# A change to a kernel

A Trainium2 kernel in raw Bass. Each change is traced through the code before it is run; then its result is given, and at the end why.

## The inputs

From the reference program:

~~~python
D_MODEL = 1024
BATCH = 1
SEQ = 1024
DEPTH = 1
GRID_W = 64
CTX_LEN = 256
D_MIX = D_MODEL
F_WIDTH = D_MIX // 4
N_FGROUPS = 4
FGROUP_DIM = F_WIDTH // N_FGROUPS
SSD_WIDTH = D_MIX - F_WIDTH
SSD_HEAD_DIM = 64
SSD_HEADS = SSD_WIDTH // SSD_HEAD_DIM
SSD_GROUPS = 4
HEADS_PER_GROUP = SSD_HEADS // SSD_GROUPS
D_STATE = 128
BC_WIDTH = SSD_GROUPS * D_STATE
CONV_DIM = SSD_WIDTH + 2 * BC_WIDTH
D_CONV = 7
CHUNK = 128
XBC_OFF = F_WIDTH + SSD_WIDTH
IN_WIDTH = XBC_OFF + CONV_DIM + 2 * SSD_HEADS
D_FF = -(-8 * D_MODEL // (3 * 256)) * 256
N_MOD = 6
EPS = 1e-6
DEPTH_2 = 2
N_MIXERS = 2
N_ATTN_LAYERS = (DEPTH_2 + 1) // 2
N_POOL_LAYERS = DEPTH_2 // 2
N_HEADS = 16
QK_NOPE_DIM = 64
QK_ROPE_DIM = 32
V_HEAD_DIM = 64
Q_LORA_RANK = 256
KV_LORA_RANK = 128
ROPE_THETA = 10000.0
Q_BLOCK = 128
POOL_WINDOWS = (2, 4, 8, 16)
N_POOL_GROUPS = 4
POOL_GROUP_DIM = D_MODEL // N_POOL_GROUPS
N_EXPERT_GROUPS = 8
EXPERTS_PER_GROUP = 8
TOP_K_IN_GROUP = 2
D_EXPERT = 256
LN_EPS = 1e-5
def setup_inputs(seed=0):
    out = dict(first_inputs(seed))
    for name, value in second_inputs(seed + 1).items():
        if name != "x":
            out[name + "_2"] = value
    return out
def setup_inputs(seed=0):
    import zlib
    import numpy as np
    out = dict(_drawn_inputs(seed))
    spreads = {}
    factors = {'ctx': 3.363,
     'b_ada': 2.746,
     'conv_b': 6.462,
     'd_skip': 7.714,
     'mla_q_norm_2': 8.0,
     'mla_kv_norm_2': 8.0,
     'pool_b_2': 3.255,
     'moe_b_grp_2': 21.82,
     'moe_b_exp_2': 24.087}
    for name, (base, spread) in spreads.items():
        noise = np.random.default_rng([zlib.crc32(name.encode()), seed]).standard_normal(out[name].shape)
        drawn = base * np.exp(spread * noise) if base else spread * noise
        out[name] = __import__('jax').numpy.asarray(drawn.astype(out[name].dtype))
    for name, factor in factors.items():
        out[name] = (out[name] * factor).astype(out[name].dtype)
    return out
~~~

## The kernel

This version passes the check below. Parts that the changes do not touch are left out, as marked.

~~~python
from contextlib import ExitStack
import numpy as np
import concourse.bass as bass
from concourse import mybir
F32 = mybir.dt.float32
F32R = mybir.dt.float32r
I32 = mybir.dt.int32
U32 = mybir.dt.uint32
BF16 = mybir.dt.bfloat16
ALU = mybir.AluOpType
ACT = mybir.ActivationFunctionType
AX = mybir.AxisListType
ds = bass.ds
P = 128
L = 1024
D = 1024
LC = 256
NT = L // P
NTC = LC // P
KD = D // P
# ... lines 21 to 28 left out
NCV = CONV // P
# ... lines 30 to 40 left out
LINE = 512
AH = 16
QL, KVL, RD = 256, 128, 32
# ... lines 44 to 54 left out
GRANULES, PIECE = 3, 2048
# ... lines 56 to 59 left out
C_ID, C_UP, C_LO, C_SUP, C_NEG, C_IOTA, C_TOK, C_CB, C_SB, C_FREQ = 0, 128, 256, 384, 512, 640, 768, 784, 912, 1040
# ... lines 61 to 68 left out
COL_GSSD, COL_QN, COL_KVN, COL_CB, COL_LN = 32, 38, 40, 41, 41 + NCV
def constant_table():
    t = np.zeros((P, C_W), np.float32)
    i = np.arange(P)
    t[:, C_ID:C_ID + P] = np.eye(P)
# ... lines 74 to 105 left out
def dft_table():
    n = np.arange(L // 4)
    a = [2 * np.pi * (np.outer(n, 4 * n + r) % L) / L for r in CLASSES]
    t = np.stack([np.stack([np.cos(x), np.sin(x)], 1) for x in a])
    return t.reshape(4, 2, P, 2, L // 4).transpose(0, 2, 1, 3, 4).astype(np.float32)
def band_table():
    i = np.arange(P)
    t = np.zeros((P, len(WINS), 2 * P + 16), np.float32)
    for g, win in enumerate(WINS):
# ... lines 115 to 117 left out
        t[:, g, P:2 * P] = inside / np.minimum(i + 1, win)[None] - np.eye(P)
        t[:, g, 2 * P:] = (back + P < win)[:, 0:16] / win
    return t
def keep_busy(pe, K, bank, count):
    for _ in range(count):
        pe.matmul(K.ps[bank][:, :], K.cst[:, C_ID:C_ID + P], K.cst[:, 0:512], start=True, stop=True)
def modulation(nc, K, A):
    NTT = NT + NTC
# ... lines 126 to 133 stand in the diff
        modT = sb("modT", [P, 16, 2])
        small, rows_t, cols_ok, silu_ok = K.sem("small_in"), K.sem("rows_t"), K.sem("cols_ok"), K.sem("silu_ok")
        w_in = [K.sem(f"ada_w{k}") for k in range(KD)]
# ... lines 137 to 149 stand in the diff
                    v = A[name]
                    flat = v if len(v.shape) == 1 else v.rearrange("a n -> (a n)")
                    sp.dma_start(rows[at:at + n, :], flat.rearrange("(a p) -> a p", p=P)).then_inc(small, 16)
                    at += n
                sp.dma_start(rows[at:at + KD, :], A["ln_g_2"][0, 1].rearrange("(a p) -> a p", p=P)).then_inc(small, 16)
# ... lines 155 to 163 stand in the diff
                sp.dma_start(K.G1[:, :], A["g_post_mix"].to_broadcast([P, D])).then_inc(K.g_in, 16)
                sp.dma_start(K.G2[:, :], A["g_post_ffn"].to_broadcast([P, D])).then_inc(K.g_in, 16)
            @block.tensor
            def _(pe):
# ... lines 168 to 198 stand in the diff
                dve.tensor_copy(K.cols[:, :], K.ps[7][:, 0:NCOL]).then_inc(cols_ok, 1)
                dve.wait_ge(sq, NTT)
# ... lines 201 to 251 stand in the diff
    K.wu = flat[:, 6 * L:8 * L].rearrange("p (k n) -> p k n", k=KD)
    K.late = [flat[:, 10 * L:12 * L], flat[:, 12 * L:14 * L]]
    K.z_in, K.u_in, K.dt_in, K.g_in = (K.sem("pj_" + n) for n in ("z_in", "u_in", "dt_in", "g_in"))
def load_projection_weights(sp, K, A):
    w_dram = A["w_in"][0].rearrange("(k p) n -> p k n", p=P)
    sp.dma_start(K.wdt[:, :, :], w_dram[:, :, DT0:INW]).then_inc(K.dt_in, 16)
    for h in range(2):
# ... lines 259 to 261 left out
def projections(nc, K, A):
    w_dram = A["w_in"][0].rearrange("(k p) n -> p k n", p=P)
    XF, XFc, HT, HTc, ZT = K.XF, K.XFc, K.HT, K.HTc, K.ZT
    V = XF[:, 10:14, :].rearrange("p a b -> p (a b)").rearrange("p (t n) -> p t n", n=512)
    HH, HHc, HL, HLc = K.HH, K.HHc, K.HL, K.HLc
    ps = K.ps
    wz, wu, wdt = K.wz, K.wu, K.wdt[:, :, :]
    uT = XF[:, 8:10, :]
    NCTX = 5
    with ExitStack() as ctx:
        def sb(n, s, d=F32):
            return ctx.enter_context(nc.sbuf_tensor("pj_" + n, s, d))
        with nc.sbuf_tensor("pj_zh1", [P, KD, 256], F32R) as under:
            zh1 = under
        wbuf = sb("w", [P, 2, KD, P])
        with nc.sbuf_tensor("pj_zh0", [P, KD, 512], F32R) as under:
            zh = [under, zh1]
        with nc.sbuf_tensor("pj_uh", [P, KD, 256], F32R) as under:
            uh = under
        zl = K.XL[:, 0:6 * L].rearrange("p (k n) -> p k n", k=KD)
        ul = K.XL[:, 6 * L:8 * L].rearrange("p (k n) -> p k n", k=KD)
# ... lines 283 to 287 left out
        cb = K.cols[:, COL_CB:COL_CB + NCV]
        RW = ROW + 2 * HALF
        pad = [sb(f"pad{s}", [P, L // ROW, RW]) for s in range(2)]
        padc = [sb(f"padc{s}", [P, LC + 2 * HALF]) for s in range(2)]
        acc = [sb(f"acc{s}", [P, L // ROW, ROW]) for s in range(2)]
        with nc.sbuf_tensor("pj_dT", [P, 3 * P], F32) as turned:
            dT = turned[:, :]
# ... lines 295 to 301 left out
        mm = [K.sem(f"pj_mm{s}") for s in range(2)]
# ... lines 303 to 306 left out
        mod, bada = (acc[s][:, :, :].rearrange("p r n -> p (r n)") for s in range(2))
        b_in, l_mm, l_ev, l_tr, l_br, l_bv = (K.sem("pj_l" + n) for n in ("bin", "mm", "ev", "tr", "br", "bv"))
        l_in = [K.sem(f"pj_lin{s}") for s in range(2)]
        modT, l_ok, one = sb("modT", [P, 16]), K.sem("pj_lok"), sb("one", [P, P])
        ident = K.cst[:, C_ID:C_ID + P]
        GATES = [(K.G1, 0, 1, 0, 6), (K.G1, 1, 1, 1, 7), (K.G2, 0, 2, 2, 6), (K.G2, 1, 2, 3, 7)]
        with nc.Block() as block:
            @block.sync
            def _(sp):
# ... lines 316 to 323 left out
                for j in range(4):
                    for r in range(2):
                        at = 2048 * (r + 1) + 512 * j
                        sp.dma_start(bada[32 * j:32 * j + 1, r * 512:(r + 1) * 512], A["b_ada"][:, at:at + 512]).then_inc(b_in, 16)
# ... lines 328 to 348 left out
            def _(pe):
                for s in range(2):
                    pe.sem_inc(mm[s], 1)
# ... lines 352 to 396 left out
                for m in range(2):
                    cols = slice(m * P, (m + 1) * P)
# ... lines 399 to 528 left out
            def _(pool):
                pool.memset(dT, 0.0).then_inc(dt_zero, 1)
                pool.memset(one[:, :], 1.0).then_inc(zero, 1)
                for s in range(2):
                    pool.wait_ge(z_out[s], 16 * NT)
                    pool.memset(pad[s][:, :, :], 0.0)
                    last = pool.memset(padc[s][:, :], 0.0)
                last.then_inc(zero, 1)
            @block.vector
            def _(dve):
                def low_inputs(h, k):
                    dve.wait_ge(h_hi, h * KD + k + 1)
                    dve.wait_ge(dt_k, k + 1)
                    cols = slice(h * 512, (h + 1) * 512)
# ... lines 543 to 559 left out
                turned = ps[6][:, 0:3 * P].rearrange("p (u j n) -> p j u n", u=3, j=4)
# ... lines 561 to 567 left out
                for r in range(2):
                    dve.wait_ge(l_mm, KD * (r + 1))
                    for j in range(4):
                        q, cols = slice(32 * j, 32 * j + 1), slice(r * 512, (r + 1) * 512)
# ... lines 572 to 640 left out
def ssd(nc, K, A):
    XF, XFc, TOK, ps, cst = K.XF, K.XFc, K.TOK, K.ps, K.cst
    Y = XF[:, 0:6, :].rearrange("p a b -> p (a b)").rearrange("p (t n) -> p t n", n=SW)
    K.Y = Y
    ident = cst[:, C_ID:C_ID + P]
    xfc = XFc[:, :, :].rearrange("p a b -> p (a b)")
    NTT = NT + NTC
# ... lines 648 to 653 left out
        def sb(n, s, d=F32):
            return ctx.enter_context(nc.sbuf_tensor("sd_" + n, s, d))
# ... lines 656 to 683 left out
        K.v_back, K.z_back = K.sem("sd_vback"), K.sem("sd_zback")
# ... lines 685 to 939 left out
    Y, ZT, V, HT, X, ps = K.Y, K.ZT, K.V, K.HT, K.X, K.ps
    ident = K.cst[:, C_ID:C_ID + P]
# ... lines 942 to 944 left out
        def sb(n, s, d=F32):
            return ctx.enter_context(nc.sbuf_tensor("mo_" + n, s, d))
# ... lines 947 to 959 left out
        x_in = [K.sem(f"mo_x{s}") for s in range(2)]
        (wo_in, four, gat, sq, sqd, rt, inv, nrm, tr, eva, evv, f_ev, mm, cpy, sq2, var2, rt2, fin, addd) = (K.sem("mo_" + n) for n in (
            "woin", "four", "gat", "sq", "sqd", "rt", "inv", "nrm", "tr", "eva", "evv", "fev", "mm", "cpy", "sq2", "var2", "rt2", "fin", "addd"))
        K.x_out = [K.sem(f"mo_xout{t}") for t in range(NT)]
        with nc.Block() as block:
            @block.sync
            def _(sp):
                for n in range(NDFT):
                    sp.dma_start(dft[:, n], A["dft"][n]).then_inc(dft_in[n], 16)
                sp.dma_start(wo, A["w_out"][0].rearrange("(k p) n -> p k n", p=P)).then_inc(wo_in, 16)
                for t in range(NT):
                    if t >= 2:
                        sp.wait_ge(addd, t - 1)
                    sp.dma_start(xin[:, t % 2], A["x"][0, t * P:(t + 1) * P, :]).then_inc(x_in[t % 2], 16)
                    if t >= 2:
                        sp.dma_start(K.xrow[(t - 2) * P:(t - 1) * P, :], X[:, t - 2, :]).then_inc(K.x_out[t - 2], 16)
                for t in range(NT - 2, NT):
                    sp.wait_ge(addd, t + 1)
                    sp.dma_start(K.xrow[t * P:(t + 1) * P, :], X[:, t, :]).then_inc(K.x_out[t], 16)
# ... lines 979 to 1143 left out
            def _(pool):
                pool.wait_ge(wo_in, 16)
                pool.wait_ge(four, len(CLASSES))
                for n in range(2):
                    pool.tensor_copy(w_hi[n], wo[:, n, :])
                    pool.wait_ge(f_ev, n + 3)
                    pool.tensor_copy(m_hi[n], HT[:, n, 0:512]).then_inc(s_first, 1)
# ... lines 1151 to 1153 left out
def gate_up(nc, K, A, xreg, xreg_r):
    ps, X = K.ps, K.X
    ident = K.cst[:, C_ID:C_ID + P]
    UNITS = 2 * NPAIR
    w_dram = [A[name][0].rearrange("(k p) n -> p k n", p=P) for name in ("w_gate", "w_up")]
    with ExitStack() as ctx:
        def sb(n, s, d=F32):
            return ctx.enter_context(nc.sbuf_tensor("gu_" + n, s, d))
# ... lines 1162 to 1172 left out
        sums, ms = sb("s", [P, 4, 4, P]), sb("ms", [P, 4, 512])
        first = K.G1[:, 0:512]
        raw = [sb("raw", [P, KD, 2 * P])[:, :, :], xreg[:, 8 * D:10 * D].rearrange("p (k n) -> p k n", k=KD)]
        ss, rs = K.x_ss, K.G1[:, 512:512 + NT]
# ... lines 1177 to 1190 left out
        K.gu_silud = silud
# ... lines 1192 to 1211 left out
        with nc.Block() as block:
# ... lines 1213 to 1239 left out
            def _(pe):
                keep_busy(pe, K, 7, 2)
                def turn(g):
                    k, h = tile_group(g)
                    if g >= 7:
                        evicted(pe, g - 7)
                    pe.wait_ge(scaled, 4 * h + 4)
                    for j in range(4):
                        last = pe.transpose(turned_bank(g)[:, j * P:(j + 1) * P], X[:, 4 * h + j, k * P:(k + 1) * P], ident)
                    last.then_inc(tr, 1)
# ... lines 1250 to 1281 left out
            def _(act):
                act.wait_ge(var, 1)
                act.activation(rs[:, :], ss[:, :], ACT.Sqrt).then_inc(root, 1)
                def evict(g):
                    k, h = tile_group(g)
                    act.wait_ge(tr, g + 1)
                    act.activation(hi[g // 4][:, k % 4, :], turned_bank(g), ACT.Identity, scale=K.A2[:, k:k + 1],
                                   bias=K.B2[:, k:k + 1]).then_inc(b_hi, 1)
# ... lines 1290 to 1338 left out
            def _(dve):
# ... lines 1340 to 1369 left out
                def combine(u, i):
                    m, out = u % 2, (gate, mid)[u % 2]
                    bank = [ps[4 * m + n] for n in range(4)]
# ... lines 1373 to 1481 left out
    K.dn_raw = [xreg[:, 6 * D + s * D:6 * D + (s + 1) * D].rearrange("p (a n) -> p a n", n=512) for s in (2, 3, 0, 1)]
    K.dn_in = [K.sem(f"dn_r{s}") for s in range(NRAW)]
# ... lines 1484 to 1494 left out
def down(nc, K, A, xreg):
    ps, X = K.ps, K.X
    NSLOT, NX, LATER = 4, 4, 4
    LAST = len(STEPS)
    LAST_PAIR = NPAIR - 1
    with ExitStack() as ctx:
        def sb(n, s, d=F32):
            return ctx.enter_context(nc.sbuf_tensor("dn_" + n, s, d))
        ops = [sb(f"op{s}", [P, 4, 512], F32R) for s in range(NSLOT)]
        raw = K.dn_raw
        K.dn_extra = extra = sb("extra", [P, NRAW, 512])
        t1, t2 = sb("t1", [P, NPAIR, 512]), sb("t2", [P, NPAIR, 512])
        xin = sb("xin", [P, NX, D])
        sq, root, eps = sb("sq", [P, 2, NT]), sb("root", [P, NT]), sb("eps", [P, 1])
# ... lines 1509 to 1513 left out
        x_in = [K.sem(f"dn_x{s}") for s in range(NX)]
# ... lines 1515 to 1526 left out
        with nc.Block() as block:
# ... lines 1528 to 1549 left out
            def _(pe):
                for n, (x, p) in enumerate(STEPS):
                    op = ops[n % NSLOT]
                    pe.wait_ge(d_lo, n + 1)
                    for j in range(4):
                        if p == 0 and x in (P5, P3):
                            pe.wait_ge(copied, (j if x == P5 else 4 + j) + 1)
                        if p == 0 and x >= P6:
                            pe.wait_ge(post, 4 * (x - 3) + j + 1)
                        for m, w, z in ((1, 0, 0), (1, 2, 1), (3, 0, 2)):
                            last = pe.matmul(product(x, j), op[:, m, j * P:(j + 1) * P], op[:, w, :],
                                             start=p == 0 and z == 0, stop=p == NPAIR - 1 and z == 2)
                    last.then_inc(done, 1)
                pe.wait_ge(post, 20)
                keep_busy(pe, K, 7, 12)
            @block.scalar
            def _(act):
                def split(n):
# ... lines 1568 to 1577 left out
                    else:
                        act.activation(op[:, 0:2, :], raw[n % NRAW], ACT.Copy).then_inc(d_hi, 1)
# ... lines 1580 to 1584 left out
                def square(t, h, counted):
                    act.wait_ge(post, counted)
                    cols = slice(0, D) if h is None else slice(512 * h, 512 * (h + 1))
                    act.activation(junk[:, cols], X[:, t, cols], ACT.Square, accum_out=sq[:, h or 0, t:t + 1]).then_inc(squared, 1)
                    act.drain()
                def square_root(t):
                    if t >= 4:
                        act.wait_ge(total, t - 3)
                    act.activation(root[:, t:t + 1], sq[:, 0, t:t + 1], ACT.Sqrt, scale=1.0 / D, bias=eps[:, 0:1]).then_inc(rooted, 1)
# ... lines 1594 to 1611 left out
            def _(pool):
                pool.memset(eps[:, :], EPS).then_inc(ones, 1)
                def gain(t, h, counted):
                    pool.wait_ge(squared, counted)
                    cols = slice(0, D) if h is None else slice(512 * h, 512 * (h + 1))
                    pool.tensor_tensor(X[:, t, cols], X[:, t, cols], K.G2[:, cols], ALU.mult).then_inc(gained, 1)
                for j in range(4):
                    gain(j, None, j + 1)
                for j in range(4):
                    gain(4 + j, 1, 4 + j + 1)
                for j in range(4):
                    gain(4 + j, 0, 8 + j + 1)
            @block.vector
            def _(dve):
# ... lines 1626 to 1654 left out
                def finish(t):
                    dve.wait_ge(rooted, t + 1)
                    dve.reciprocal(root[:, t:t + 1], root[:, t:t + 1])
                    dve.drain()
                    dve.wait_ge(gained, t + 1 if t < 4 else t + 5)
                    dve.wait_ge(x_in[t % NX], 16 * (t // NX + 1))
                    dve.scalar_tensor_tensor(out=X[:, t, :], in0=X[:, t, :], scalar=root[:, t:t + 1], in1=xin[:, t % NX, :],
                                             op0=ALU.mult, op1=ALU.add).then_inc(fin, 1)
                for n, (x, p) in enumerate(STEPS):
# ... lines 1664 to 1678 left out
                for j in range(4):
                    dve.wait_ge(squared, 8 + j + 1)
                    dve.tensor_tensor(sq[:, 0, 4 + j:5 + j], sq[:, 0, 4 + j:5 + j], sq[:, 1, 4 + j:5 + j], ALU.add).then_inc(total, 1)
# ... lines 1682 to 1684 left out
def first_block(nc, K, A, lasting):
    K.midrow = nc.dram_tensor("midrow", [P, 7, NPAIR, 512], F32).ap()
    with ExitStack() as ctx, ExitStack() as x_ctx, ExitStack() as h_ctx:
        def right(stack, n, s, d=F32, line=32):
            return stack.enter_context(nc.sbuf_tensor(n, s, d, side="right", align_bytes=line))
        K.x_ss = right(ctx, "x_ss", [P, NT])
        K.G1, K.G2 = right(ctx, "G1", [P, D], line=LINE), right(ctx, "G2", [P, D])
# ... lines 1692 to 1694 left out
        K.HH = [h.rearrange("p (k n) -> p k n", k=KD) for h in half]
        K.HHc = high[:, KD * 512:KD * 512 + KD * LC].rearrange("p (k n) -> p k n", k=KD)
        xreg = right(x_ctx, "x1", [P, 10 * D])
        K.XC = xreg[:, :].rearrange("p (t n) -> p t n", n=D)
        K.X = K.XC[:, 0:NT, :]
        K.ZT = xreg[:, 0:NT * SW].rearrange("p (t n) -> p t n", n=SW)
        K.V = xreg[:, NT * SW:NT * SW + NT * 512].rearrange("p (t n) -> p t n", n=512)
        with ExitStack() as under:
            low = right(under, "h1r", [P, 10 * D], F32R)
        K.HL = low[:, 0:KD * L].rearrange("p (k t) -> p k t", t=L)
        K.HLc = low[:, KD * L:KD * L + KD * LC].rearrange("p (k t) -> p k t", t=LC)
        hreg = right(h_ctx, "h1", [P, 10 * D])
        K.HT = hreg[:, 0:KD * L].rearrange("p (k t) -> p k t", t=L)
        K.HTc = hreg[:, KD * L:KD * L + KD * LC].rearrange("p (k t) -> p k t", t=LC)
        K.TOK = hreg[:, :].rearrange("p (t n) -> p t n", n=SW + 512)
        K.hraw = hreg[:, :]
        with ExitStack() as ssd_ctx:
            def sb2(n, s, d=F32):
                return ssd_ctx.enter_context(nc.sbuf_tensor(n, s, d))
            with nc.sbuf_tensor("XFr", [P, NCV, L], F32R, align_bytes=LINE) as under:
                K.XL = under[:, :, :].rearrange("p a b -> p (a b)")
            K.XF = ssd_ctx.enter_context(nc.sbuf_tensor("XF", [P, NCV, L], F32, align_bytes=LINE))
            with nc.sbuf_tensor("XFcr", [P, 10 * LC], F32R) as under:
                small = [under[:, 512 * i:512 * (i + 1)] for i in range(5)]
            K.XFc = sb2("XFc", [P, 10, LC])
            K.spare = [low[:, 8 * D:9 * D], low[:, 9 * D:], high[:, 8 * D:9 * D], high[:, 9 * D:]], small
            K.dtr, K.dtb, K.alog, K.dskip = sb2("dtr", [P, NT + NTC, 24]), sb2("dtb", [P, 24]), sb2("alog", [P, 24]), sb2("dskip", [P, NH])
            K.wdt, K.cT = sb2("wdt", [P, KD, 24]), sb2("cT", [P, 16])
# ... lines 1723 to 1729 stand in the diff
            mixer_output(nc, K, A)
        h_ctx.close()
        gate_up(nc, K, A, xreg, high)
        K.X = lasting.enter_context(nc.sbuf_tensor("x2", [P, NT, D], F32, align_bytes=LINE))[:, :, :]
        down(nc, K, A, xreg)
def split_places(K, spare):
    used = [0]
    def place(*shape):
        n = shape[0] * shape[1]
        at, used[0] = used[0], used[0] + n
        return spare[:, at:at + n].rearrange("p (a n) -> p a n", n=shape[1])
    K.wq_hi, K.wq_lo = ([[None, None] for s in range(2)] for n in range(2))
    K.wk_hi, K.wk_lo = [None, None], [None, None]
# ... lines 1743 to 1747 left out
        K.wk_hi[s], K.wk_lo[s] = place(2, 64), place(2, 64)
    K.CKV_hi, K.CKV_lo = place(1, L)[:, 0, :], place(1, L)[:, 0, :]
    K.CQ_hi = place(2, L)
# ... lines 1751 to 1773 left out
        last = pool.tensor_tensor(lo, x[:, :, :], hi.bitcast(F32), ALU.subtract)
    return last
def latents(nc, K, A):
    X, HT, ps, cst = K.X, K.HT, K.ps, K.cst
    ident = cst[:, C_ID:C_ID + P]
# ... lines 1779 to 1781 left out
    with ExitStack() as ctx:
        def sb(n, s, d=F32):
            return ctx.enter_context(nc.sbuf_tensor("la_" + n, s, d))
# ... lines 1785 to 1791 left out
        ang, turn, co, si, tm = (sb(n, [P, NT, 16]) for n in ("ang", "turn", "co", "si", "tm"))
        ki = sb("ki", [P, NT, 16], I32)
        (w_in, p_in, pr, tr0, ev0, mm, ev, sq, var, rt, rc, nm, rope, sins, tr, eva, evv, vmm, ve, one) = (K.sem("la_" + n) for n in (
            "w_in", "p_in", "pr", "tr0", "ev0", "mm", "ev", "sq", "var", "rt", "rc", "nm", "rope", "sins", "tr", "eva", "evv", "vmm", "ve", "one"))
        src = [(T3, 0), (T3, 64), (KR, 0), (KR, 64), (lat, QL), (lat, 0), (lat, P)]
# ... lines 1797 to 1802 left out
        with nc.Block() as block:
            @block.sync
            def _(sp):
                sp.dma_start(posi[:, :], A["positions_2"][0].rearrange("(a p) -> a p", p=P)).then_inc(p_in, 16)
                sp.dma_start(w[:, :, :], A["mla_w_in_2"][0].rearrange("(k p) n -> p k n", p=P)).then_inc(w_in, 16)
                sp.dma_start(K.WKV[:, :, :], A["mla_w_ukv_2"][0].rearrange("p (h n) -> p h n", n=P)).then_inc(w_in, 16)
                load_query_weights(sp, K, A, 0, q_in)
                sp.dma_start(K.xrow.rearrange("(t p) n -> p t n", p=P), X).then_inc(stored, 16)
                sp.wait_ge(stored, 16)
            @block.tensor
            def _(pe):
# ... lines 1814 to 1821 left out
                pe.transpose(ps[6][:, 0:NT], posr[:, :], ident[0:NT, 0:NT]).then_inc(pr, 1)
                pe.wait_ge(w_in, 32)
                for t in range(NT):
# ... lines 1825 to 1829 left out
                    last.then_inc(mm, 1)
                pe.wait_ge(rope, 1)
                for n in range(NS):
# ... lines 1833 to 1839 left out
                    last.then_inc(tr, 1)
                pe.wait_ge(eva, len(src))
                pe.wait_ge(evv, len(src))
# ... lines 1843 to 1849 left out
            def _(act):
                for n in range(2 * NT):
                    t, h = n // 2, n % 2
                    act.wait_ge(tr0, n + 1)
                    act.activation(HT[:, 4 * h:4 * h + 4, t * P:(t + 1) * P], ps[n % 4][:, :].rearrange("p (k q) -> p k q", q=P), ACT.Copy).then_inc(ev0, 1)
# ... lines 1855 to 1857 left out
                for t in range(NT):
                    act.wait_ge(mm, t + 1)
                    act.activation(lat[:, t, :], ps[4 + t % 2][:, 0:LAT], ACT.Copy).then_inc(ev, 1)
# ... lines 1861 to 1863 left out
                    act.activation(junk[:, 0:KVL], lat[:, t, QL:QL + KVL], ACT.Square, accum_out=ss[:, 1, t:t + 1]).then_inc(sq, 1)
                    act.drain()
                act.wait_ge(var, 1)
                act.activation(ss[:, :, :], ss[:, :, :], ACT.Sqrt).then_inc(rt, 1)
                for n in range(0, NS, 2):
                    act.wait_ge(tr, n + 1)
                    to, rows, col = goes[n // 2]
                    if col is None:
                        act.activation(to[rows, 0:512], ps[n % 4][rows, :], ACT.Copy).then_inc(eva, 1)
                    else:
                        act.activation(to[:, 0:512], ps[n % 4][:, :], ACT.Identity, scale=K.cols[:, col:col + 1], bias=0.0).then_inc(eva, 1)
# ... lines 1875 to 1878 left out
            def _(pool):
                for c in (0, P):
                    pool.memset(T3[:, :, c:c + 64], SCALE)
                    last = pool.memset(KR[:, :, c:c + 64], 0.0)
                last.then_inc(one, 1)
                pool.memset(zero[:, :, :], 0.0)
                pool.drain()
                pool.wait_ge(q_in, 80)
                turn_query_weights(pool, K, 0, zero)
                pool.wait_ge(mm, NT)
                split_query_weights(pool, K, 0)
# ... lines 1890 to 1972 left out
def attention(nc, K, A):
    ps, cst = K.ps, K.cst
    ident = cst[:, C_ID:C_ID + P]
    OF = K.HT
    TURNS_ = attention_turns()
    at = {turn: n for n, turn in enumerate(TURNS_)}
    with ExitStack() as ctx:
        def sb(n, s, d=F32):
            return ctx.enter_context(nc.sbuf_tensor("at_" + n, s, d))
# ... lines 1982 to 1989 left out
        sums, rs = sb("sums", [P, 2, NT, 2]), sb("rs", [P, 2, NT, 2])
# ... lines 1991 to 1994 left out
        def bank(n):
            return K.psum[:, 2 * (n % 2):2 * (n % 2) + 2, :].rearrange("p b n -> p (b n)")
        def high(m):
            return sum(1 for n in range(m) if PAIR_ITEMS[n % NI][1] >= 4)
        def turned(m):
            return m + high(m)
        last_of_group = {15: 0, 7: 1}
        with nc.Block() as block:
            @block.sync
            def _(sp):
                for p in range(1, HEAD_PAIRS):
                    if p >= 2:
                        sp.wait_ge(item, at["q", p - 2, 1] + 1)
                    load_query_weights(sp, K, A, p, w_in[p % 2])
                sp.wait_ge(item, at["q", HEAD_PAIRS - 1, 1] + 1)
                sp.dma_start(K.WO[:, :, :], A["mla_w_o_2"][0].rearrange("(k p) n -> p k n", p=P)).then_inc(K.wo_in, 16)
# ... lines 2011 to 2031 left out
            def _(pe):
# ... lines 2033 to 2042 left out
                def keys(n, p):
# ... lines 2044 to 2046 left out
                    for c in range(2):
                        cols = slice(c * 512, (c + 1) * 512)
# ... lines 2049 to 2051 left out
                def queries(n, p, w):
                    bank_free(n)
                    for c in range(2):
                        cols = slice(c * 512, (c + 1) * 512)
# ... lines 2056 to 2075 left out
                def turn(p, i):
                    m = NI * p + i
                    t = PAIR_ITEMS[i][1]
                    pe.wait_ge(ex, m + 1)
                    for b in range(0, t + 1, 4):
                        if b == 0:
                            pe.wait_ge(tv, m)
                        else:
                            pe.wait_ge(ta, high(m))
                        for k in range(b, min(b + 4, t + 1)):
                            last = pe.transpose(ps[4 + b // 4][:, (k - b) * P:(k - b + 1) * P], PR[m % 3][:, k * P:(k + 1) * P], ident)
                        last.then_inc(tT, 1)
# ... lines 2088 to 2209 left out
def attention_output(nc, K, A, R):
    OF, X, ps, HT = K.HT, K.X, K.ps, K.VV
    ident = K.cst[:, C_ID:C_ID + P]
    NR = 8 + NE
    with ExitStack() as ctx:
        def sb(n, s, d=F32):
            return ctx.enter_context(nc.sbuf_tensor("ao_" + n, s, d))
# ... lines 2217 to 2224 left out
        x_in = [K.sem(f"ao_x{t}") for t in range(NT)]
        (mm, done, gb_in, wr_in, var, root, rstd, normed, bd, turned, copied, lg, stored) = (K.sem("ao_" + n) for n in (
            "mm", "done", "gb_in", "wr_in", "var", "root", "rstd", "normed", "bd", "turned", "copied", "lg", "stored"))
        with nc.Block() as block:
# ... lines 2229 to 2247 left out
            def _(pe):
                def turn(t):
                    pe.wait_ge(bd, t + 1)
                    if t >= 1:
                        pe.wait_ge(copied, 2 * t)
                    for h in range(2):
                        for k in range(4):
                            last = pe.transpose(ps[4 + h][:, k * P:(k + 1) * P], X[:, t, (4 * h + k) * P:(4 * h + k + 1) * P], ident)
                        last.then_inc(turned, 1)
                def logits(t):
# ... lines 2258 to 2260 left out
                    bank, at = R.place[t]
# ... lines 2262 to 2265 left out
                def products(t, h, k):
                    cols = slice(h * 512, (h + 1) * 512)
# ... lines 2268 to 2362 left out
        def sb(n, s, d=F32):
            return ctx.enter_context(nc.sbuf_tensor("mla_" + n, s, d))
# ... lines 2365 to 2368 left out
        K.CQ = ctx.enter_context(nc.sbuf_tensor("mla_CQ", [P, 2, L], F32, align_bytes=LINE))
        K.CKV = sb("CKV", [P, L])
        K.KT = [[sb(f"KT{s}{w}", [P, L]) for w in range(2)] for s in range(2)]
        K.CS = [sb(f"CS{w}", [P, L]) for w in range(2)]
        K.VV = sb("VV", [P, NT, D])
        K.wo_in = K.sem("mla_wo_in", lasting=True)
        pairs = ExitStack()
        K.wq = [[pairs.enter_context(nc.sbuf_tensor(f"mla_wq{s}{w}", [P, 2, P], F32, side="right")) for w in range(2)] for s in range(2)]
        K.wk = [pairs.enter_context(nc.sbuf_tensor(f"mla_wk{s}", [P, 2, 64], F32, side="right")) for s in range(2)]
# ... lines 2378 to 2383 left out
        K.WO = sb("WO", [P, KD, D])
# ... lines 2385 to 2387 left out
        K.routing = R = routing_buffers(nc, K, "ro0_", (6, 7, 0), ((0, 4), (4, NT - 1), (NT - 1, NT)))
        attention_output(nc, K, A, R)
def expert_weights(sp, K, A, layer, e, slot, sem):
    src = A["moe_w"][layer][ds(e, 1)].rearrange("e g p n -> p (e g) n")
# ... lines 2392 to 2411 left out
    return (K.known_in[KNOWN.index(n)], 64) if n in KNOWN else (K.g_in[n % AHEAD], landed(n))
def load_piece(sp, K, A, layer, n, j, e, sem):
    src = A["moe_w"][layer][ds(e, 1)][:, n % GRANULES].rearrange("e p n -> p (e n)")
# ... lines 2415 to 2429 left out
    R.calls, R.ctx = calls, ExitStack()
    R.place = {t: (bank, t - a) for bank, (a, b) in zip(banks, calls) for t in range(a, b)}
    NR = 8 + NE
    def sb(n, s, d=F32):
        return R.ctx.enter_context(nc.sbuf_tensor(tag + n, s, d, side="right"))
# ... lines 2435 to 2449 left out
    cst, NR, n, ts = K.cst, 8 + NE, b - a, slice(a, b)
    def iota(w):
        return cst[:, C_IOTA:C_IOTA + w].unsqueeze(1).to_broadcast([P, n, w])
    bank, at = R.place[a]
# ... lines 2454 to 2489 left out
    pool.indirect_dma_start(place, None, K.xrow, bass.IndirectOffsetOnAxis(ap=K.GIDX[:, q:q + 1], axis=0),
                            bounds_check=L - 1, oob_is_err=False).then_inc(sem, 16)
def routing(nc, K, A, layer, tag, R):
    ps, cst = K.ps, K.cst
# ... lines 2494 to 2496 left out
        def sb(n, s, d=F32):
            return ctx.enter_context(nc.sbuf_tensor(tag + n, s, d))
# ... lines 2499 to 2504 left out
        one, before, code, numbers = (sb(n, [P, P], BF16) for n in ("one", "before", "code", "numbers"))
# ... lines 2506 to 2515 left out
            def _(sp):
                load_known(sp, K, A, layer, 7, 8)
                sp.wait_ge(order_ok, 1)
                first = ranked(sp, K, TURNS[0])
                for n, j in AT_ONCE:
                    if n < GRANULES:
                        load_piece(sp, K, A, layer, n, j, first[j], K.g_in[n % AHEAD])
            @block.gpsimd
            def _(pool):
                pool.memset(one[:, :], 1.0).then_inc(ones_ok, 1)
                pool.tensor_copy(before[:, :], cst[:, C_SUP:C_SUP + P]).then_inc(before_ok, 1)
                by_rank = cst[:, C_IOTA:C_IOTA + P].rearrange("p (j b a) -> p j b a", j=GROUPS, a=4)
                pool.tensor_copy(numbers[:, :].rearrange("p (j a b) -> p j b a", j=GROUPS, a=4), by_rank).then_inc(numbers_ok, 1)
# ... lines 2529 to 2560 left out
            def _(act):
                act.wait_ge(R.sub, 2 * len(R.calls))
                act.activation(xe[:, :, :], xe[:, :, :], ACT.Exp).then_inc(exd, 1)
                act.activation(r_[:, 0, :], r_[:, 0, :], ACT.Exp).then_inc(exd, 1)
                for xg in gather_buffers(K):
                    act.activation(xg.rearrange("p (k n) -> p k n", n=P), cst[:, C_ID:C_ID + P].unsqueeze(1).to_broadcast([P, KD, P]),
                                   ACT.Copy, scale=0.0)
# ... lines 2568 to 2644 left out
    ps, cst, F = K.ps, K.cst, K.F
    with ExitStack() as ctx:
        def sb(n, s, d=F32):
            return ctx.enter_context(nc.sbuf_tensor(tag + n, s, d))
# ... lines 2649 to 2651 left out
        base, at, ge, rwf, blf = (sb(n, [P, 2 * NT]) for n in ("base", "at", "ge", "rwf", "blf"))
# ... lines 2653 to 2658 left out
            def _(pool):
                pool.memset(one_f[:, :], 1.0).then_inc(ones_ok, 1)
            @block.sync
            def _(sp):
                sp.wait_ge(tmm, 2 * NT)
            @block.scalar
            def _(act):
                act.wait_ge(tmm, 2 * NT)
            @block.tensor
            def _(pe):
                pe.wait_ge(ones_ok, 1)
                pe.wait_ge(dv_ok, 1)
                pe.matmul(ps[1][:, 0:NE], one_f[:, :], DV[:, :], start=True, stop=True)
                pe.matmul(ps[0][0:NE, 0:1], cst[0:NE, C_UP:C_UP + NE], K.ovc[:, :], start=True, stop=True).then_inc(dv_mm, 1)
                pe.wait_ge(oe_ok, 1)
                pe.matmul(ps[5][0:1, 0:OVER], one_f[:, 0:1], OC[:, :], start=True, stop=True).then_inc(eo_mm, 1)
                for n in range(2 * NT):
                    pe.wait_ge(oh_ok, n + 1)
                    pe.matmul(ps[6][:, 0:OVER], RO[n % 2][:, :], BO[n % 2][:, :], start=n == 0, stop=n == 2 * NT - 1).then_inc(tmm, 1)
# ... lines 2678 to 2730 left out
    ps, cst = K.ps, K.cst
    ident = cst[:, C_ID:C_ID + P]
# ... lines 2733 to 2737 left out
    turned = [sum((n + 1) // 2 for n in passes[:x]) for x in range(NW)]
# ... lines 2739 to 2742 left out
        same = [r for r in range(q) if bank_pair(r) == bank_pair(q)]
# ... lines 2744 to 2747 left out
    def sb(n, s, d=F32):
        return ctx.enter_context(nc.sbuf_tensor(tag + n, s, d))
# ... lines 2750 to 2756 left out
    E.turned, E.multiplied, E.before_last, E.scattered = tx, ym, end[NW - 2], [(sc[i], 16 * len(range(i, MAIN, NY))) for i in range(NY)]
# ... lines 2758 to 2948 left out
    ps, cst = K.ps, K.cst
    ident = cst[:, C_ID:C_ID + P]
# ... lines 2951 to 2966 left out
        def wait(eng, sem, b, n, least=0):
# ... lines 2968 to 3134 left out
        def sb(n, s, d=F32):
            return ctx.enter_context(nc.sbuf_tensor(f"moe{layer}_" + n, s, d, align_bytes=LINE))
        sb("room", [P, IN_RING, PIECE], F32)
        flat = K.weights[:, :, :].rearrange("p s n -> p (s n)")
        K.place = ring_places(K)
        K.g_in, K.known_in = [K.sem(f"moe{layer}_g{s}") for s in range(AHEAD)], K.known[layer]
        K.last_in = [K.sem(f"moe{layer}_last{k}") for k in range(2)]
        chosen = ExitStack()
        K.F = chosen.enter_context(nc.sbuf_tensor(f"moe{layer}_F", [P, 5, 2 * NT], F32))
        K.ovc = chosen.enter_context(nc.sbuf_tensor(f"moe{layer}_ovc", [NE, 1], F32))
# ... lines 3145 to 3147 left out
        K.WE = [w.rearrange("p (g n) -> p g n", n=PIECE) for w in raw]
        K.W13 = [w[:, 0:KD * 2 * DE].rearrange("p (k j n) -> p k j n", k=KD, j=2) for w in raw]
        K.W2 = [w[:, KD * 2 * DE:].rearrange("p (k n) -> p k n", k=2) for w in raw]
# ... lines 3151 to 3164 left out
            def _(sp):
                first.sync(sp)
                second.sync(sp)
            @block.gpsimd
            def _(pool):
                first.gpsimd(pool)
                second.gpsimd(pool)
            @block.tensor
            def _(pe):
                first.tensor(pe)
                if second.tensor is not None:
                    second.tensor(pe)
            @block.scalar
            def _(act):
                first.scalar(act)
                second.scalar(act)
            @block.vector
            def _(dve):
                first.vector(dve)
                second.vector(dve)
def between_experts(nc, K, A, R, ctx, E):
    ps = K.ps
    ident = K.cst[:, C_ID:C_ID + P]
# ... lines 3188 to 3190 left out
    def sb(n, s, d=F32):
        return ctx.enter_context(nc.sbuf_tensor("be_" + n, s, d))
# ... lines 3193 to 3418 left out
        def turn(t):
            pe.wait_ge(out, t + 1)
            if t >= 1:
                pe.wait_ge(copied, 2 * t)
            for h in range(2):
                for k in range(4):
                    last = pe.transpose(ps[6 + h][:, k * P:(k + 1) * P], X[:, t, (4 * h + k) * P:(4 * h + k + 1) * P], ident)
                last.then_inc(turned, 1)
# ... lines 3427 to 3448 left out
    def sb(n, s, d=F32):
        return ctx.enter_context(nc.sbuf_tensor("fn_" + n, s, d))
# ... lines 3451 to 3462 left out
    def bank(t):
        return K.psum[:, 2 * (t // 2):2 * (t // 2) + 2, :].rearrange("p a n -> p (a n)")
# ... lines 3465 to 3573 left out
        def sb(n, s, d=F32):
            return ctx.enter_context(nc.sbuf_tensor(n, s, d))
# ... lines 3576 to 3595 left out
    def sem(name, lasting=False):
        s = nc.alloc_semaphore(name=name)
        if not lasting:
            held.append(s)
        return s
# ... lines 3601 to 3607 left out
        def sb(n, s, d=F32):
            return ctx.enter_context(nc.sbuf_tensor(n, s, d))
# ... lines 3610 to 3647 left out
~~~

## The check

Each version is built for the chip and then run in the instruction-level simulator with its race detector on. The run must end, and the outputs must be finite and agree with the reference within bounds. A version can fail by a data race, a semaphore race, a deadlock, NaN or inf, wrong values, a read of memory that it has not written, or a refusal by the build. The simulator fills memory that was never written with NaN and refuses most reads of bytes that still belong to an earlier tile. The race detector takes semaphore waits and drains, with what follows from them, as order. Queue order serves between TensorE's matmuls and transposes, except in the row-tile case below; on another engine it does not order a compute instruction's write after an earlier compute instruction's read, whatever the distance. It also counts as data races, when nothing orders them, two engines on one PSUM bank and 32-partition quadrant, reads included; two matmuls from different row tiles of one tiling mode into one bank and quadrant; and two Pool instructions in which different Q7 cores both read or both write the same 16 partitions, the cores being counted from each operand's start partition. A wait on an engine's compute instruction covers its earlier compute instructions. Most reads of SBUF or PSUM bytes last written under another tensor's name are refused, padding included.

## Change 1, to the kernel above

~~~diff
--- before.py
+++ after.py
@@ -126,8 +126,9 @@
     with ExitStack() as ctx:
         def sb(n, s, d=F32):
             return ctx.enter_context(nc.sbuf_tensor("ada_" + n, s, d))
-        more = sb("w", [P, 3, 4 * 512])
-        slabs = [K.hraw[:, i * 2048:(i + 1) * 2048] for i in range(5)] + [more[:, i, :] for i in range(3)]
+        more = sb("w", [P, 5, 4 * 512])
+        flat = K.XF[:, :, :].rearrange("p a b -> p (a b)")
+        slabs = [flat[:, 8 * L + i * 2048:8 * L + (i + 1) * 2048] for i in range(3)] + [more[:, i, :] for i in range(5)]
         rows = sb("rows", [NCOL, P])
         mod = sb("mod", [P, 512])
         bada = sb("bada", [P, 512])
@@ -137,13 +138,24 @@
         mm, ev, tr, ok = K.sem("ada_mm"), K.sem("ada_ev"), K.sem("ada_tr"), K.sem("ada_ok")
         ss, rs, junk = sb("ss", [P, NTT]), sb("rs", [P, NTT]), sb("junk", [P, D])
         x_in = [K.sem(f"ada_x{t}") for t in range(NTT)]
-        sq, var, root, inv = (K.sem("ada_" + n) for n in ("sq", "var", "root", "inv"))
+        sq, var, root, inv, scaled_a, scaled_v, turned, out_a, out_v, ab = (
+            K.sem("ada_" + n) for n in ("sq", "var", "root", "inv", "scaleda", "scaledv", "turned", "outa", "outv", "ab"))
+        blocks = [(0, 4), (4, 4), (NT, NTC)]
+        groups = [(k, t, n) for t, n in blocks for k in range(KD)]
+        NBK = 4
+        BY_ACT, BY_DVE = (0, 2, 5, 7), (1, 3, 4, 6, 8, 9)
+        AFFINE_ACT, AFFINE_DVE = (1, 3, 6), (0, 2, 4, 5, 7)
+        def turned_place(k, t, n):
+            return K.HT[:, k, t * P:(t + n) * P] if t < NT else K.HTc[:, k, (t - NT) * P:(t - NT + n) * P]
         vecs = [("c", 8), ("c_ctx", 8), ("g_pre_mix", 8), ("g_pre_ffn", 8), ("g_ssd", 6),
                 ("mla_q_norm_2", 2), ("mla_kv_norm_2", 1), ("conv_b", NCV)]
         ident = K.cst[:, C_ID:C_ID + P]
         with nc.Block() as block:
             @block.sync
             def _(sp):
+                for t in range(NTT):
+                    src = A["x"][0, t * P:(t + 1) * P, :] if t < NT else A["ctx"][0, (t - NT) * P:(t - NT + 1) * P, :]
+                    sp.dma_start(K.XC[:, t, :], src).then_inc(x_in[t], 16)
                 sp.dma_start(K.cst[:, :], A["consts"]).then_inc(small, 16)
                 at = 0
                 for name, n in vecs:
@@ -155,9 +167,6 @@
                 for j in range(4):
                     for v in range(2):
                         sp.dma_start(bada[32 * j + v:32 * j + v + 1, :], A["b_ada"][:, j * 512:(j + 1) * 512]).then_inc(small, 16)
-                for t in range(NTT):
-                    src = A["x"][0, t * P:(t + 1) * P, :] if t < NT else A["ctx"][0, (t - NT) * P:(t - NT + 1) * P, :]
-                    sp.dma_start(K.XC[:, t, :], src).then_inc(x_in[t], 16)
                 for k in range(KD):
                     sp.dma_start(slabs[k], A["w_ada"][0][k * P:(k + 1) * P, 0:2048]).then_inc(w_in[k], 16)
                 load_projection_weights(sp, K, A)
@@ -168,31 +177,65 @@
                 pe.wait_ge(small, 16 * (len(vecs) + 10))
                 pe.transpose(K.ps[7][:, 0:NCOL], rows[:, :], ident[0:NCOL, 0:NCOL]).then_inc(rows_t, 1)
                 pe.wait_ge(silu_ok, 1)
-                for k in range(KD):
+                def modulate(k):
                     pe.wait_ge(w_in[k], 16)
                     for j in range(4):
-                        last = pe.matmul(K.ps[0][32 * j:32 * j + 2, :], K.cT[:, k:16:8], slabs[k][:, j * 512:(j + 1) * 512],
+                        last = pe.matmul(K.ps[4][32 * j:32 * j + 2, :], K.cT[:, k:16:8], slabs[k][:, j * 512:(j + 1) * 512],
                                          start=k == 0, stop=k == KD - 1)
-                last.then_inc(mm, 1)
+                    if k == KD - 1:
+                        last.then_inc(mm, 1)
+                def turn(a, b):
+                    for g in range(a, b):
+                        k, t, n = groups[g]
+                        pe.wait_ge(scaled_a, sum(1 for x in BY_ACT if x < t + n))
+                        pe.wait_ge(scaled_v, sum(1 for x in BY_DVE if x < t + n))
+                        if g >= NBK:
+                            pe.wait_ge(out_v if g % 2 == 0 else out_a, (g - NBK) // 2 + 1)
+                        for j in range(n):
+                            last = pe.transpose(K.ps[g % NBK][:, j * P:(j + 1) * P], K.XC[:, t + j, k * P:(k + 1) * P], ident)
+                        last.then_inc(turned, 1)
+                for k in range(3):
+                    modulate(k)
+                turn(0, 4)
+                modulate(3)
+                turn(4, 8)
+                modulate(4)
+                turn(8, 12)
+                modulate(5)
+                turn(12, 16)
+                modulate(6)
+                turn(16, 24)
+                modulate(7)
                 pe.wait_ge(ev, 1)
                 for q in range(16):
                     j, i = q // 4, q % 4
-                    last = pe.transpose(K.ps[4 + j][:, 2 * i:2 * i + 2], mod[32 * j:32 * j + 2, i * P:(i + 1) * P],
+                    last = pe.transpose(K.ps[5][:, 2 * q:2 * q + 2], mod[32 * j:32 * j + 2, i * P:(i + 1) * P],
                                         ident[32 * j:32 * j + 2, 32 * j:32 * j + 2])
                 last.then_inc(tr, 1)
             @block.scalar
             def _(act):
-                act.wait_ge(cols_ok, 1)
-                act.activation(K.cT[:, :], K.cols[:, 0:16], ACT.Silu).then_inc(silu_ok, 1)
                 for t in range(NTT):
+                    if t == NT - 1:
+                        act.wait_ge(cols_ok, 1)
+                        act.activation(K.cT[:, :], K.cols[:, 0:16], ACT.Silu).then_inc(silu_ok, 1)
                     act.wait_ge(x_in[t], 16)
                     act.activation(junk[:, :], K.XC[:, t, :], ACT.Square, accum_out=ss[:, t:t + 1]).then_inc(sq, 1)
                     act.drain()
                 act.wait_ge(var, 1)
                 act.activation(rs[:, :], ss[:, :], ACT.Sqrt).then_inc(root, 1)
                 act.wait_ge(inv, 1)
-                for t in range(NTT):
-                    act.activation(K.XC[:, t, :], K.XC[:, t, :], ACT.Identity, scale=rs[:, t:t + 1], bias=0.0)
+                for t in BY_ACT:
+                    act.activation(K.XC[:, t, :], K.XC[:, t, :], ACT.Identity, scale=rs[:, t:t + 1], bias=0.0).then_inc(scaled_a, 1)
+                for g, (k, t, n) in enumerate(groups):
+                    if g % 2 == 1:
+                        act.wait_ge(turned, g + 1)
+                        act.activation(turned_place(k, t, n), K.ps[g % NBK][:, 0:n * P], ACT.Copy).then_inc(out_a, 1)
+                act.wait_ge(ab, 4)
+                act.wait_ge(out_a, len(groups) // 2)
+                act.wait_ge(out_v, len(groups) // 2)
+                for k in AFFINE_ACT:
+                    act.activation(K.HT[:, k, :], K.HT[:, k, :], ACT.Identity, scale=K.A1[:, k:k + 1], bias=K.B1[:, k:k + 1])
+                    act.activation(K.HTc[:, k, :], K.HTc[:, k, :], ACT.Identity, scale=K.A1c[:, k:k + 1], bias=K.B1c[:, k:k + 1])
             @block.vector
             def _(dve):
                 dve.wait_ge(rows_t, 1)
@@ -201,51 +244,32 @@
                 dve.tensor_scalar(ss[:, :], ss[:, :], 1.0 / D, EPS, ALU.mult, ALU.add).then_inc(var, 1)
                 dve.wait_ge(root, 1)
                 dve.reciprocal(rs[:, :], rs[:, :]).then_inc(inv, 1)
+                dve.wait_ge(inv, 1)
+                for t in BY_DVE:
+                    dve.tensor_scalar(K.XC[:, t, :], K.XC[:, t, :], rs[:, t:t + 1], 0.0, ALU.mult, ALU.add).then_inc(scaled_v, 1)
+                for g, (k, t, n) in enumerate(groups):
+                    if g % 2 == 0:
+                        dve.wait_ge(turned, g + 1)
+                        dve.tensor_copy(turned_place(k, t, n), K.ps[g % NBK][:, 0:n * P]).then_inc(out_v, 1)
                 dve.wait_ge(mm, 1)
                 for j in range(4):
                     r = slice(32 * j, 32 * j + 2)
-                    last = dve.tensor_tensor(mod[r, :], K.ps[0][r, :], bada[r, :], ALU.add)
+                    last = dve.tensor_tensor(mod[r, :], K.ps[4][r, :], bada[r, :], ALU.add)
                 last.then_inc(ev, 1)
                 dve.wait_ge(tr, 1)
-                for j in range(4):
-                    dve.tensor_copy(modT[:, 4 * j:4 * j + 4, :], K.ps[4 + j][:, 0:8].rearrange("p (i v) -> p i v", v=2)).then_inc(ok, 1)
-                dve.wait_ge(ok, 4)
+                dve.tensor_copy(modT[:, :, :], K.ps[5][:, 0:32].rearrange("p (i v) -> p i v", v=2)).then_inc(ok, 1)
+                dve.wait_ge(ok, 1)
                 for dst, v in ((K.A1, 0), (K.A1c, 1)):
                     dve.scalar_tensor_tensor(out=dst[:, :], in0=modT[:, 8:16, v], scalar=1.0, in1=K.cols[:, 16:24],
-                                             op0=ALU.add, op1=ALU.mult)
+                                             op0=ALU.add, op1=ALU.mult).then_inc(ab, 1)
                 for dst, v in ((K.B1, 0), (K.B1c, 1)):
-                    dve.tensor_copy(dst[:, :], modT[:, 0:8, v])
-def normed_to_feature_major(nc, K, tag, norm, jobs):
-    groups = [(k, t0, t, min(4, n - t), dst, A_, B_) for t0, n, dst, A_, B_ in jobs
-              for t in range(0, n, 4) for k in range(KD)]
-    NBK = 4
-    tr, ev_v, ev_a = K.sem(tag + "_tr"), K.sem(tag + "_ev_v"), K.sem(tag + "_ev_a")
-    def bank(g):
-        return K.ps[g % NBK]
-    with nc.Block() as block:
-        @block.scalar
-        def _(act):
-            for g, (k, t0, t, n, dst, A_, B_) in enumerate(groups):
-                if g % 2 == 1:
-                    act.wait_ge(tr, g + 1)
-                    act.activation(dst[:, k, t * P:(t + n) * P], bank(g)[:, 0:n * P], ACT.Identity,
-                                   scale=A_[:, k:k + 1], bias=B_[:, k:k + 1]).then_inc(ev_a, 1)
-        @block.vector
-        def _(dve):
-            for g, (k, t0, t, n, dst, A_, B_) in enumerate(groups):
-                if g % 2 == 0:
-                    dve.wait_ge(tr, g + 1)
-                    dve.tensor_scalar(dst[:, k, t * P:(t + n) * P], bank(g)[:, 0:n * P],
-                                      A_[:, k:k + 1], B_[:, k:k + 1], ALU.mult, ALU.add).then_inc(ev_v, 1)
-        @block.tensor
-        def _(pe):
-            for g, (k, t0, t, n, dst, A_, B_) in enumerate(groups):
-                if g >= NBK:
-                    pe.wait_ge(ev_v if g % 2 == 0 else ev_a, (g - NBK) // 2 + 1)
-                for j in range(n):
-                    last = pe.transpose(bank(g)[:, j * P:(j + 1) * P], norm[:, t0 + t + j, k * P:(k + 1) * P],
-                                        K.cst[:, C_ID:C_ID + P])
-                last.then_inc(tr, 1)
+                    dve.tensor_copy(dst[:, :], modT[:, 0:8, v]).then_inc(ab, 1)
+                dve.wait_ge(ab, 4)
+                dve.wait_ge(out_a, len(groups) // 2)
+                dve.wait_ge(out_v, len(groups) // 2)
+                for k in AFFINE_DVE:
+                    dve.tensor_scalar(K.HT[:, k, :], K.HT[:, k, :], K.A1[:, k:k + 1], K.B1[:, k:k + 1], ALU.mult, ALU.add)
+                    dve.tensor_scalar(K.HTc[:, k, :], K.HTc[:, k, :], K.A1c[:, k:k + 1], K.B1c[:, k:k + 1], ALU.mult, ALU.add)
 def projection_weights(K):
     flat = K.XF[:, :, :].rearrange("p a b -> p (a b)")
     K.wz = flat[:, 0:6 * L].rearrange("p (k n) -> p k n", k=KD)
@@ -1723,7 +1747,6 @@
             K.A1c, K.B1c = K.A2, K.B2
             projection_weights(K)
             modulation(nc, K, A)
-            normed_to_feature_major(nc, K, "pre", K.XC, [(0, NT, K.HT, K.A1, K.B1), (NT, NTC, K.HTc, K.A1c, K.B1c)])
             projections(nc, K, A)
             K.clear()
             ssd(nc, K, A)
~~~

### Trace

1. The hunks in order:
   - Slabs: `more` grows from 3 to 5 pieces of 2048 floats. Five slabs leave `K.hraw`, and three move to `flat[:, 8 * L ...]` of XF.
   - Setup: new semaphores `scaled_a, scaled_v, turned, out_a, out_v, ab`, and lists `blocks`, `groups`, `BY_*`, `AFFINE_*`.
   - SP: the x and ctx loads go to the front of the queue.
   - PE: accumulation moves from bank 0 to bank 4. XC transposes are interleaved on banks 0-3. The 16 small transposes move from banks 4-7 to bank 5 alone.
   - ACT: Silu moves to trip 7. Scaling is split, with odd evictions and the affine for k = 1, 3, 6 added.
   - DVE: a share of the scaling, even evictions, one `modT` copy, `ab` increments and the affine for the other k.
   - `normed_to_feature_major` and its call are removed.

2. Slab placement. XF is `[P, NCV, L]`. The reference's CONV_DIM is 768 + 1024 = 1792, so NCV is 14. The three slabs occupy 8192..14336, which is exactly the end. `projection_weights` puts `wz` at 0:6L and `wu` at 6L:8L, so the printed weight destinations are disjoint. `K.late` covers 10L:14L, but its load lines are left out. The slabs are written by DMA under XF and read under XF after `pe.wait_ge(w_in[k], 16)`. HT, whose bytes the old slabs shared, is now free for early evictions. This closes on the printed lines.

3. Space, in bytes per partition.
   - Right side: G1 and G2 8192, `x_ss` 32, x1 40960, h1 40960.
   - Left side: XF 57344, XFc 10240; dtr, dtb, alog, dskip, wdt and cT together 2032.
   - ada: `more` 40960, rows 512, mod and bada 4096, modT 128, ss and rs 80, junk 4096.
   - That is 209632. Constants reach column 1056 at least (4224), and the cols and affine vectors add about 380, giving about 214236.

   Does that fit? The Trainium skill's SBUF page gives 229376 active and about 212992 after a 16 KiB descriptor reserve. The sum is below the first and some 1.2 KiB above the second. The lines that set the kernel's reserve are left out, so a refusal remains possible but is not shown.

4. Input and startup waits. SP issues ten x/ctx loads, each on its own `x_in[t]`, then the constants and vectors. `small` gets 1 (cst) + 8 vecs + 1 (ln_g_2) + 8 bada = 18 increments, and PE waits for 16 * (8 + 10). That agrees.
   ACT squares t = 0..6, then at t = 7 waits `cols_ok`, which DVE gives after `rows_t`. PE gives `rows_t` before it waits on `silu_ok`. Does this close a cycle? DVE increments `cols_ok` before it waits for `sq`, so no.

5. Scaling. ACT takes 0, 2, 5, 7 and DVE takes 1, 3, 4, 6, 8, 9; together these are all ten tiles. DVE waits on its own `inv` before using `rs`, so the pointer scalar is ordered. For g = 0 (t = 0, n = 4) PE needs scaled_a 2 and scaled_v 2. For g = 8 (t = 4) it needs 4 and 4, and for g = 16 (t = 8, n = 2) it needs 4 and 6. Each count covers exactly the producers of the tiles read.

6. Bank rotation. There are 24 groups. Even g use banks 0 and 2 with DVE, odd g banks 1 and 3 with ACT. At g = 4 PE waits out_v 1, which is g = 0. At g = 5 it waits out_a 1, which is g = 1. At g = 12 it waits out_v 5, which covers g = 8. At g = 23 it waits out_a 10, which covers g = 19. The right reader has left each bank. ACT and DVE never share a bank here, and PE's concurrent accumulation is in bank 4.
   The matmuls depend only on `w_in` and `cT`, and the evictions depend only on `turned`, so no slot cycle appears. `turn` calls cover 0..23.

7. Accumulation in bank 4. Outputs `32 * j:32 * j + 2` are four column quadrants with full 128-row contraction, so each has its own zero region, with `start` only at k = 0. Transposes between them write other banks. k = 7 increments `mm` after the last matmul, and the skill says matmuls complete in program order. DVE then reads bank 4. This closes.

8. The small transposes. The new lines are
   `last = pe.transpose(K.ps[5][:, 2 * q:2 * q + 2], mod[32 * j:32 * j + 2, i * P:(i + 1) * P],` with the identity at `[32 * j:32 * j + 2, ...]`.
   q = 0..3 have operands at partitions 0-1, q = 4..7 at 32-33, q = 8..11 at 64-65 and q = 12..15 at 96-97. The TensorE page says the row tile position follows the operands' start partition, so these are row tiles 0, 32, 64 and 96. Each has the same two-row contraction and 128 output partitions, hence the same tiling mode.
   The removed line wrote `K.ps[4 + j]`, one bank per row tile. The new line writes all of them to bank 5, all four quadrants. Do disjoint columns (2q) help? The PSUM page says different row tiles may not access one bank at the same time, and that two such writes into one bank and quadrant collide; the rule is by bank, not address.
   Is anything between q = 3 and q = 4? The loop has no wait, and `last.then_inc(tr, 1)` comes only after q = 15. The check grants queue order on TensorE "except in the row-tile case below". So q = 3 and q = 4 are unordered writes to bank 5, and likewise 7/8 and 11/12.

9. `modT` copy. Bank 5 columns 0:32 are viewed as `(i v)`, with i = q and v the row, so `modT[:, q, v]` matches the old 4j + i layout. `ok` is now 1, with a wait for 1. Indexing is sound.

10. Affine. `ab` reaches 4: two scalar_tensor_tensor and two copies. ACT and DVE both wait for ab 4, out_a 12 and out_v 12; each parity has 12 groups. The in-place updates cover k = 1, 3, 6 and k = 0, 2, 4, 5, 7, which are disjoint and complete. Applying A and B after the eviction gives the same formula as the removed eviction. HTc uses A1c and B1c.

11. Weighing. Counts, values and liveness close. The space total is tight and hangs on an unprinted reserve. The shared bank 5 follows from printed lines on every schedule: different row tiles, one tiling mode, one bank, the same quadrants, no ordering. The forecast is a data race reported among the 16 small transposes, with a build refusal for space as the alternative.

Verdict before the run: it fails with a data race (chance of passing: 5 in 100).

### Result

The version failed with a data race.

~~~text
PsumBankConflict: PSUM bank conflict (core 0): PE WRITE(psum) and the earlier PE WRITE(psum) both use PSUM bank 5, partitions 0-31, and nothing orders them: the earlier instruction is PE instruction #117 and engine PE is only synchronized with PE instructions through #113. PSUM collision: two Tensor Engine matmuls from different row tiles (stationary operands at SBUF partitions 0 and 32, tiling mode 32x128) write the same PSUM bank quadrant (partitions 0-127 and 0-127) without ordering. The PE array runs different row tiles of one tiling mode concurrently; on trn2 this is NRT error 1004 (PSUM_COLLISION) at 4 or more fp32 columns per matmul and silently wrong sums at 1-2 columns.
Prior Instruction I-291 :  PE Matmult out=[dt.float32@psum_set+2566:[[4096, 128], [1, 2]]] in=[dt.float32@cst_set:[[1244, 2], [1, 2]], dt.float32@ada_mod_set+384:[[512, 2], [1, 128]]] start_tensor_calc=True stop_tensor_calc=True is_transpose=True tile_size=(32, 128) tile_position=(0, 0) 
Current Instruction I-292 :  PE Matmult out=[dt.float32@psum_set+2568:[[4096, 128], [1, 2]]] in=[dt.float32@cst_set+39840:[[1244, 2], [1, 2]], dt.float32@ada_mod_set+16384:[[512, 2], [1, 128]]] start_tensor_calc=True stop_tensor_calc=True is_transpose=True tile_size=(32, 128) tile_position=(32, 0) 
~~~

## Trying a fix

Step 8 found this: instructions I-291 and I-292 are q = 3 and q = 4, row tiles 0 and 32 in mode 32x128, both in bank 5. Each row tile can be given its own bank. Banks 4 to 7 serve, since `ev` and `silu_ok` already free banks 4 and 7.

~~~diff
--- before.py
+++ after.py
@@ -210,5 +210,5 @@
                 for q in range(16):
                     j, i = q // 4, q % 4
-                    last = pe.transpose(K.ps[5][:, 2 * q:2 * q + 2], mod[32 * j:32 * j + 2, i * P:(i + 1) * P],
+                    last = pe.transpose(K.ps[4 + j][:, 2 * i:2 * i + 2], mod[32 * j:32 * j + 2, i * P:(i + 1) * P],
                                         ident[32 * j:32 * j + 2, 32 * j:32 * j + 2])
                 last.then_inc(tr, 1)
@@ -258,6 +258,7 @@
                 last.then_inc(ev, 1)
                 dve.wait_ge(tr, 1)
-                dve.tensor_copy(modT[:, :, :], K.ps[5][:, 0:32].rearrange("p (i v) -> p i v", v=2)).then_inc(ok, 1)
-                dve.wait_ge(ok, 1)
+                for j in range(4):
+                    dve.tensor_copy(modT[:, 4 * j:4 * j + 4, :], K.ps[4 + j][:, 0:8].rearrange("p (i v) -> p i v", v=2)).then_inc(ok, 1)
+                dve.wait_ge(ok, 4)
                 for dst, v in ((K.A1, 0), (K.A1c, 1)):
                     dve.scalar_tensor_tensor(out=dst[:, :], in0=modT[:, 8:16, v], scalar=1.0, in1=K.cols[:, 16:24],
~~~

Each row tile writes a bank of its own, so no pair can collide. Bank 4 held the accumulation, but PE waits for `ev`, which follows both the last matmul and the DVE reads. Bank 7 was read before `cols_ok`, hence before `silu_ok`. Four copies match the wait for 4, and no SBUF is added. The remaining risk is a second fault later on, such as a left-out load into the XF slabs' bytes; it looks small. Chance of passing: 88 in 100.

The patched version passed the check.

The pass confirms that one bank per row tile removes the collision and hides no second fault that the check sees; it was not run on a chip. The patch cures the fault. It gives up the packing into bank 5 and the single `modT` copy, keeps the interleaved transposes and the early evictions, and adds no wait among the transposes. A bank for each row tile was one cure and not the only one: waits in the tensor queue on the completion of each row tile's last transpose would also have ordered the writes within bank 5.

## Why change 1 failed

The deciding rule, in the check and the Trainium skill's PSUM page, is that different row tiles of one tiling mode may not write one bank and quadrant unordered; disjoint columns do not help. Before the change `K.ps[4 + j]` gave each row tile its own bank. The fault is one of the chip too: the message gives error 1004 on trn2 at 4 or more fp32 columns per matmul and silently wrong sums at 1-2, and these transposes write 2 columns.

The trace in hindsight. The forecast was right, by the right cause, and step 8, which holds, decided it. Step 3 left a build refusal open because the reserve lines are not printed; the failing version was built and run as far as the collision, and the patched version, with the same buffers, passed, so space sufficed. That pass also bears out, in the simulator, the startup waits of step 4, the bank rotation of step 6 and the affine of step 10, and it covers the `K.late` load that step 2 left open. The pairs 7/8 and 11/12 break the same rule; the message names only the first pair found.

To carry over. When small TensorE outputs are packed into one PSUM bank, check the start partitions of the operands: matmuls or transposes of one tiling mode whose operands lie in different row tiles, and whose outputs share a 32-partition quadrant, need separate banks, or a wait or an explicit drain between them, even at disjoint columns.
